# A change to a kernel

A Trainium2 kernel in Tile. Each change is traced through the code before it is run; then its result is given, and at the end why.

## The inputs

From the reference program:

~~~python
D_MODEL = 1024
BATCH = 1
SEQ = 1024
DEPTH = 1
CHUNK = 64
N_PREV_CHUNKS = 8
BAND_CHUNKS = N_PREV_CHUNKS + 1
N_HEADS = 16
HEAD_DIM = 64
D_ATTN = N_HEADS * HEAD_DIM
D_CONV = D_MODEL
CONV_WIDTH = 3
MAX_REL = 256
D_FF = 4 * D_MODEL
N_BRANCHES = 2
EPS = 1e-6
NEG_INF = -1e30
kernel_name = "chunk_causal_hybrid_attn_shortconv_block"
_drawn_inputs = setup_inputs
def setup_inputs(seed: int = 0) -> dict:
    key = jax.random.key(seed)
    ks = jax.random.split(key, 20)
    f32 = jnp.float32
    d_in = 3 * D_ATTN + 3 * D_CONV
    return {
        "x": jax.random.normal(ks[0], (BATCH, SEQ, D_MODEL), f32),
        "norm1_g": 1.0 + 0.05 * jax.random.normal(ks[1], (D_MODEL,), f32),
        "w_in": jax.random.normal(ks[2], (D_MODEL, d_in), f32) * D_MODEL ** -0.5,
        "q_norm_g": 1.0 + 0.05 * jax.random.normal(ks[3], (HEAD_DIM,), f32),
        "k_norm_g": 1.0 + 0.05 * jax.random.normal(ks[4], (HEAD_DIM,), f32),
        "rel_bias": 0.5 * jax.random.normal(ks[5], (N_HEADS, 2 * MAX_REL + 1), f32),
        "conv_w": jax.random.normal(ks[6], (CONV_WIDTH, D_CONV), f32) * CONV_WIDTH ** -0.5,
        "conv_b": 0.02 * jax.random.normal(ks[7], (D_CONV,), f32),
        "w_attn_proj": jax.random.normal(ks[8], (D_ATTN, D_MODEL), f32) * D_ATTN ** -0.5,
        "w_conv_proj": jax.random.normal(ks[9], (D_CONV, D_MODEL), f32) * D_CONV ** -0.5,
        "w_gate": jax.random.normal(ks[10], (D_MODEL, N_BRANCHES * D_MODEL), f32) * D_MODEL ** -0.5,
        "b_gate": 0.02 * jax.random.normal(ks[11], (N_BRANCHES * D_MODEL,), f32),
        "w_out": jax.random.normal(ks[12], (D_MODEL, D_MODEL), f32) * D_MODEL ** -0.5,
        "norm2_g": 1.0 + 0.05 * jax.random.normal(ks[13], (D_MODEL,), f32),
        "w_up": jax.random.normal(ks[14], (D_MODEL, D_FF), f32) * D_MODEL ** -0.5,
        "w_down": jax.random.normal(ks[15], (D_FF, D_MODEL), f32) * D_FF ** -0.5,
    }
def setup_inputs(seed=0):
    import zlib
    import numpy as np
    out = dict(_drawn_inputs(seed))
    spreads = {}
    factors = {'q_norm_g': 8.0, 'k_norm_g': 8.0, 'conv_b': 5.523, 'b_gate': 8.0}
    for name, (base, spread) in spreads.items():
        noise = np.random.default_rng([zlib.crc32(name.encode()), seed]).standard_normal(out[name].shape)
        drawn = base * np.exp(spread * noise) if base else spread * noise
        out[name] = __import__('jax').numpy.asarray(drawn.astype(out[name].dtype))
    for name, factor in factors.items():
        out[name] = (out[name] * factor).astype(out[name].dtype)
    return out
~~~

## The kernel

This version passes the check below.

~~~python
from contextlib import ExitStack
import concourse.bass as bass
import concourse.tile as tile
from concourse import mybir
from concourse._compat import with_exitstack
from concourse.masks import make_identity
F32 = mybir.dt.float32
F32R = mybir.dt.float32r
AF = mybir.ActivationFunctionType
ALU = mybir.AluOpType
AX = mybir.AxisListType
PSUM = bass.MemoryType.PSUM
DRAM = bass.MemoryType.DRAM
P = 128
S = 1024
D = 1024
NH = 16
DH = 64
FF = 4096
NT = S // P
ND = D // P
HC = 512
EPS = 1e-6
NEG = -1e30
C_BG = 0
C_CW = 16
C_CB = 40
C_GQ = 48
C_GK = 49
C_G1 = 50
C_G2 = 58
NSV = 66
@with_exitstack
def block_kernel(ctx, tc, x, xt, wqkv, wcnv, wgate, wcp, wap, wout, wup, wdown,
                 biasw, svec, out):
    nc = tc.nc
    const = ctx.enter_context(tc.tile_pool(name="const", bufs=1))
    apool = ctx.enter_context(tc.tile_pool(name="apool", bufs=2))
    dram = ctx.enter_context(tc.tile_pool(name="dram", bufs=1, space=DRAM))
    psmm = ctx.enter_context(tc.tile_pool(name="psmm", bufs=2, space=PSUM))
    sv = const.tile([P, NSV], F32, name="sv")
    nc.sync.dma_start(sv[:], svec)
    ident = const.tile([P, P], F32, name="ident")
    make_identity(nc, ident)
    ones = const.tile([P, P], F32, name="ones")
    nc.gpsimd.memset(ones[:], 1.0)
    nhalf = const.tile([P, 4], F32, name="nhalf")
    nc.gpsimd.memset(nhalf[:], -0.5)
    gq8 = const.tile([P, 1], F32, name="gq8")
    nc.vector.tensor_scalar(gq8[:], sv[:, C_GQ:C_GQ + 1], DH ** -0.5, None, op0=ALU.mult)
    last = [None]
    def pin(ins):
        if last[0] is not None:
            tc.add_manual_dep(ins.ins, last[0].ins.name, mybir.DependencyInfo(
                mybir.DependencyClass.NoSync, mybir.DependencyReason.DATA), reason="order")
        last[0] = ins
    def matmul(ps, lhsT, rhs, start, stop):
        pin(nc.tensor.matmul(ps, lhsT, rhs, start=start, stop=stop))
    def transpose(o, i):
        pin(nc.tensor.transpose(o, i, ident[:]))
    def split(hi, lo, src, eng=None):
        return (nc.scalar.copy(hi, src),
                (eng or nc.vector).tensor_tensor(lo, src, hi.bitcast(F32), op=ALU.subtract))
    def gate(ins):
        tc.add_manual_dep(ins.ins, last[0].ins.name, mybir.DependencyInfo(
            mybir.DependencyClass.NoSync, mybir.DependencyReason.DATA), reason="order")
        return ins
    def fetch_w(src, shape, name, pool=None):
        raw = (pool or wp[0]).tile([P] + shape, F32, name=f"r_{name}", tag="raw",
                                   bufs=4 if pool else wp[2])
        nc.sync.dma_start(raw[:], src)
        return raw
    def split_w(raw, name, gated=False, eng=None):
        w = wp[0].tile([P, 2] + list(raw.shape[1:]), F32R, name=f"w_{name}", tag="w", bufs=wp[1])
        ins = split(w[:, 0], w[:, 1], raw[:], eng)
        if gated:
            for i in ins:
                gate(i)
        return w
    def load_w(src, shape, name):
        return split_w(fetch_w(src, shape, name), name)
    def load_t(src, name):
        return [load_w(src[u], [4, P], f"{name}_{u}") for u in range(2)]
    def rstd(y, t, v):
        nc.gpsimd.tensor_tensor(y, v, nhalf[:, :v.shape[1]], op=ALU.pow)
        nc.gpsimd.tensor_tensor(t, y, y, op=ALU.mult)
        nc.gpsimd.tensor_tensor(t, t, v, op=ALU.mult)
    turn = [0]
    banks = [(psmm, "mm")] * 2
    def bank(name):
        pool, tag = banks[turn[0] % len(banks)]
        turn[0] += 1
        return pool.tile([P, HC], F32, name=name, tag=tag)
    def t_stages(src, mov, evac, name, order=None):
        st = {}
        def load():
            st["w"] = load_t(src, name)
        def mm(c, kt):
            def go():
                if kt == 0:
                    st[c] = bank(f"ps_{name}_{c}")
                w = st["w"][kt // 4]
                for n, (i, j) in enumerate(((0, 0), (1, 0), (0, 1))):
                    matmul(st[c][:], w[:, i, kt % 4, :], mov[c][:, j, kt, :],
                           kt == 0 and n == 0, kt == ND - 1 and n == 2)
                if kt == ND - 1:
                    evac(c, st[c])
            return go
        return load, [[mm(c, kt) for kt in range(ND)] for c in range(2)]
    def t_layout(*a):
        load, halves = t_stages(*a)
        load()
        for h in halves:
            for f in h:
                f()
    def new_act(name):
        return [apool.tile([P, 2, ND, HC], F32R, name=f"{name}{c}", tag="act") for c in range(2)]
    hT = new_act("hT")
    rr = const.tile([P, 2, NT], F32, name="rr")
    rb = const.tile([P, S], F32, name="rb")
    att = ExitStack()
    a1 = att.enter_context(tc.tile_pool(name="a1", bufs=2))
    wp = (a1, 6, 2)
    attp = ExitStack()
    pst = attp.enter_context(tc.tile_pool(name="pst", bufs=3, space=PSUM))
    pss = attp.enter_context(tc.tile_pool(name="pss", bufs=1, space=PSUM))
    psv = attp.enter_context(tc.tile_pool(name="psv", bufs=1, space=PSUM))
    aoD = [[dram.tile([2, P, HC], F32, name=f"aoD{p}_{c}") for c in range(2)]
           for p in range(NH // 2)]
    gD = [dram.tile([P, S], F32, name=f"gD{t}") for t in range(16)]
    mcD = [dram.tile([P, S], F32, name=f"mcD{t}") for t in range(ND)]
    def row_tile(pool, st):
        xg = pool.tile([P, ND, P], F32, name=f"xt{st}", tag="xt", bufs=3)
        nc.sync.dma_start(xg[:], xt[st])
        nc.vector.tensor_tensor(xg[:], xg[:],
                                sv[:, C_G1:C_G1 + ND].unsqueeze(2).to_broadcast([P, ND, P]),
                                op=ALU.mult)
        so = (st % 4) * P
        h = hT[st // 4]
        split(h[:, 0, :, so:so + P], h[:, 1, :, so:so + P], xg[:])
    def row_scale(pool, sts):
        n, a = len(sts), sts[0]
        w = pool.tile([P, 4, 4], F32, name=f"rw{a}", tag="rw")
        ss, v, y, t = (w[:, i, :n] for i in range(4))
        for st in sts:
            xn = pool.tile([P, D], F32, name=f"xn{st}", tag="xn")
            nc.sync.dma_start(xn[:], x[st * P:(st + 1) * P, :])
            nc.scalar.activation(xn[:], xn[:], AF.Square, accum_out=w[:, 0, st - a:st - a + 1])
        nc.gpsimd.tensor_scalar(v, ss, 1.0 / D, EPS, op0=ALU.mult, op1=ALU.add)
        nc.gpsimd.tensor_scalar(rr[:, 1, a:a + n], v, EPS, None, op0=ALU.mult)
        rstd(y, t, v)
        nc.gpsimd.tensor_scalar(t, t, -0.5, 1.5, op0=ALU.mult, op1=ALU.add)
        nc.gpsimd.tensor_tensor(rr[:, 0, a:a + n], y, t, op=ALU.mult)
    PA = [slice(0, DH), slice(DH, P)]
    class Pair:
        pass
    def qkv_stages(p):
        c = Pair()
        c.ao = [None] * 2
        c.q2, c.k2, c.kk, c.qn = [None] * 2, [None] * 2, [None] * 2, [None] * 2
        c.raw, c.ws = [None] * 4, [None] * 4
        def fetch(u, pool=None):
            c.raw[u] = fetch_w(wqkv[p, u], [2, 384], f"q{p}_{u}", pool)
        def cut(u, gated=True):
            c.ws[u] = split_w(c.raw[u], f"q{p}_{u}", gated)
        def mm(st, dt):
            hf, s4 = st // 4, st % 4
            def go():
                if st == 0 and dt == 0:
                    c.vt = a1.tile([P, NT, 2, 2, DH], F32R, name=f"vt{p}", tag="vt")
                if s4 == 0 and dt == 0:
                    c.qn[hf] = a1.tile([P, 4, 2, P], F32, name=f"qn{p}_{hf}", tag="qn")
                if dt == 0:
                    c.ps = bank(f"psq{p}_{st}")
                def mms(kt, ps, first, end):
                    for i, j in ps:
                        matmul(c.ps[:, :384], hT[hf][:, i, kt, s4 * P:(s4 + 1) * P],
                               c.ws[kt // 2][:, j, kt % 2, :], first and (i, j) == (0, 0),
                               end and (i, j) == (1, 0))
                if p == 0 and st == 0:
                    mms(dt, ((0, 0), (0, 1)), dt == 0, False)
                    if dt == ND - 1:
                        for kt in range(ND):
                            mms(kt, ((1, 0),), False, kt == ND - 1)
                else:
                    mms(dt, ((0, 0), (0, 1), (1, 0)), dt == 0, dt == ND - 1)
                if dt == ND - 1:
                    evac(st, c.ps)
            return go
        def evac(st, ps):
            hf, s4 = st // 4, st % 4
            qk = ps[:, 0:256].rearrange("p (a b) -> p a b", a=4)
            sq = a1.tile([P, 4, DH], F32, name=f"sq{p}_{st}", tag="sq")
            w = a1.tile([P, 4, 4], F32, name=f"qw{p}_{st}", tag="qw")
            ss, v, y, t = (w[:, i, :] for i in range(4))
            nc.scalar.square(sq[:], qk)
            nc.vector.tensor_reduce(ss, sq[:], axis=AX.X, op=ALU.add)
            nc.gpsimd.tensor_scalar(v, ss, 1.0 / DH, rr[:, 1, st:st + 1], op0=ALU.mult, op1=ALU.add)
            rstd(y, t, v)
            nc.gpsimd.tensor_scalar(t, t, -0.5, 1.5, op0=ALU.mult, op1=ALU.add)
            nc.gpsimd.tensor_tensor(y, y, t, op=ALU.mult)
            pv = ps[:, 256:384].rearrange("p (h d) -> p h d", h=2)
            vh, vl = c.vt[:, st, :, 0, :], c.vt[:, st, :, 1, :]
            nc.scalar.activation(vh, pv, AF.Copy, scale=rr[:, 0, st:st + 1])
            nc.vector.scalar_tensor_tensor(vl, pv, rr[:, 0, st:st + 1], vh.bitcast(F32),
                                           op0=ALU.mult, op1=ALU.subtract)
            def normed():
                gate(nc.vector.tensor_tensor(
                    c.qn[hf][:, s4].rearrange("p a (h d) -> p (a h) d", h=2),
                    qk, y.unsqueeze(2).to_broadcast([P, 4, DH]), op=ALU.mult))
            later(QN[0], normed)
        def tr_q(hf):
            def go():
                tq = pst.tile([P, HC], F32, name=f"tq{p}_{hf}", tag="tp")
                for s4 in range(4):
                    transpose(tq[:, s4 * P:(s4 + 1) * P], c.qn[hf][:, s4, 0, :])
                hl = a1.tile([P, 2, HC], F32R, name=f"qh{p}_{hf}", tag="qh", bufs=1)
                nc.scalar.activation(hl[:, 0], tq[:], AF.Copy, scale=gq8[:])
                nc.vector.scalar_tensor_tensor(hl[:, 1], tq[:], gq8[:], hl[:, 0].bitcast(F32),
                                               op0=ALU.mult, op1=ALU.subtract)
                q2 = c.q2[hf] = a1.tile([P, 2, HC], F32R, name=f"q2{p}_{hf}", tag="q2", bufs=3)
                for h in range(2):
                    nc.sync.dma_start(q2[PA[h], h, :].bitcast(F32), hl[PA[h], 0].bitcast(F32))
                    nc.sync.dma_start(q2[PA[1 - h], h, :].bitcast(F32), hl[PA[h], 1].bitcast(F32))
            return go
        def tr_k(hf):
            def go():
                tk = pst.tile([P, HC], F32, name=f"tk{p}_{hf}", tag="tp")
                for s4 in range(4):
                    transpose(tk[:, s4 * P:(s4 + 1) * P], c.qn[hf][:, s4, 1, :])
                kh = a1.tile([P, HC], F32R, name=f"kh{p}_{hf}", tag="kh", bufs=1)
                kk = c.kk[hf] = a1.tile([P, HC], F32R, name=f"kk{p}_{hf}", tag="kk", bufs=3)
                gk = sv[:, C_GK:C_GK + 1]
                nc.scalar.activation(kh[:], tk[:], AF.Copy, scale=gk)
                nc.vector.scalar_tensor_tensor(kk[:], tk[:], gk, kh[:].bitcast(F32),
                                               op0=ALU.mult, op1=ALU.subtract)
                k2 = c.k2[hf] = a1.tile([P, 2, HC], F32R, name=f"k2{p}_{hf}", tag="k2", bufs=3)
                for h in range(2):
                    for o in range(2):
                        nc.sync.dma_start(k2[PA[o], h, :].bitcast(F32), kh[PA[h]].bitcast(F32))
            return go
        tiles = [[mm(st, dt) for dt in range(ND)] for st in range(NT)]
        return c, fetch, cut, tiles, [[tr_q(hf), tr_k(hf)] for hf in range(2)]
    def skip():
        pass
    biast = {}
    def load_bias(p, h):
        if p >= NH // 2:
            return
        bt = biast[p, h] = a2.tile([P, 5 * P], F32, name=f"b{p}_{h}", tag="bias")
        nc.sync.dma_start(bt[:], biasw[2 * p + h])
        nc.gpsimd.memset(bt[0:64, 576:640], NEG)
        nc.gpsimd.memset(bt[64:128, 0:64], NEG)
    def unit_stages(p, c, m, h):
        lo = slice(h * DH, h * DH + DH)
        pr = {}
        def scores(b):
            i = 2 * m + b
            k0, k1 = P * max(0, i - 4), P * (i + 1)
            w = k1 - k0
            qo = (i % 4) * P
            def go():
                sc = pss.tile([P, 2 * HC], F32, name=f"s{p}_{h}_{i}", tag="s")
                q = c.q2[i // 4][:, h, qo:qo + P]
                for f in range(2):
                    a, e = max(k0, f * HC), min(k1, (f + 1) * HC)
                    if a < e:
                        o = f * HC
                        matmul(sc[:, a:e], q, c.k2[f][:, h, a - o:e - o], True, False)
                        matmul(sc[:, a:e], q[lo], c.kk[f][lo, a - o:e - o], False, True)
                pt = a2.tile([P, 5 * P], F32, name=f"p{p}_{h}_{i}", tag="pr", bufs=4)
                sm = a2.tile([P, 3], F32, name=f"sm{p}_{h}_{i}", tag="sm", bufs=4)
                pw = pt[:, :w]
                nc.vector.tensor_tensor_reduce(pw, sc[:, k0:k1], biast[p, h][:, 5 * P - w:], -1.0,
                                               3e38, ALU.add, ALU.min, sm[:, 0:1])
                nc.scalar.activation(pw, pw, AF.Exp, bias=sm[:, 0:1], scale=-1.0,
                                     accum_out=sm[:, 1:2])
                nc.vector.reciprocal(sm[:, 2:3], sm[:, 1:2])
                nc.vector.tensor_scalar(pw, pw, sm[:, 2:3], None, op0=ALU.mult)
                pr[b] = (pt, k0)
                if i == NT - 1:
                    load_bias(p + 1, h)
            return go
        j0 = max(0, 2 * m - 4)
        items = [(j, (0, 1)) for j in range(max(0, 2 * m - 3), 2 * m + 1)]
        if 2 * m - 4 >= 0:
            items.append((2 * m - 4, (0,)))
        items.append((2 * m + 1, (1,)))
        groups, n = [[]], 0
        for it in items:
            if n + len(it[1]) > 4:
                groups.append([])
                n = 0
            groups[-1].append(it)
            n += len(it[1])
        st = {"n": 0}
        def tr(g):
            def go():
                tp = pst.tile([P, HC], F32, name=f"tp{p}_{h}_{m}_{g}", tag="tp")
                n = 0
                for j, bs in groups[g]:
                    for b in bs:
                        src, k0 = pr[b]
                        transpose(tp[:, n * P:(n + 1) * P], src[:, j * P - k0:(j + 1) * P - k0])
                        n += 1
                pt = st[g] = a2.tile([P, 2, HC], F32R, name=f"pt{p}_{h}_{m}_{g}", tag="pt", bufs=3)
                split(pt[:, 0, :n * P], pt[:, 1, :n * P], tp[:, :n * P])
            return go
        def pv(g):
            def go():
                if g == 0:
                    st["av"] = psv.tile([P, 2 * P], F32, name=f"av{p}_{h}_{m}", tag="av")
                av, n = st["av"], 0
                for j, bs in groups[g]:
                    for t in range(2):
                        matmul(av[:, bs[0] * P:(bs[-1] + 1) * P],
                               c.vt[:, j, h].rearrange("p t d -> p (t d)"),
                               st[g][:, t, n * P:(n + len(bs)) * P],
                               st["n"] == 0, st["n"] == 2 * len(items) - 1)
                        st["n"] += 1
                    n += len(bs)
                if g == len(groups) - 1:
                    if m % 2 == 0:
                        c.ao[h] = a2.tile([P, 4 * P], F32, name=f"ao{p}_{h}_{m}", tag="ao", bufs=2)
                    nc.scalar.copy(c.ao[h][:, (m % 2) * 2 * P:(m % 2 + 1) * 2 * P], av[:])
                    if m % 2:
                        for t in range(2):
                            nc.sync.dma_start(aoD[p][m // 2][t, lo, :],
                                                c.ao[h][t * DH:(t + 1) * DH, :])
            return go
        k = len(groups)
        ts = [tr(g) for g in range(k)] + [skip] * (3 - k)
        vs = [pv(g) for g in range(k)] + [skip] * (3 - k)
        return [scores(0), scores(1)], ts, vs
    now = [0]
    due = {}
    def later(n, f):
        due.setdefault(now[0] + n, []).append(f)
    def step():
        now[0] += 1
        for f in due.pop(now[0], []):
            f()
    def weave(main, fill):
        done = 0
        for n, f in enumerate(main):
            f()
            upto = len(fill) * (n + 1) // len(main)
            for g in fill[done:upto]:
                g()
            done = upto
            step()
    def plan_weights(fetch, cut):
        for n, u, f in ((18, 0, fetch), (18, 1, fetch), (28, 0, cut), (36, 1, cut),
                        (38, 2, fetch), (38, 3, fetch), (W2, 2, cut), (W3, 3, cut)):
            later(n, lambda f=f, u=u: f(u))
    W2, W3 = 60, 62
    QN = [7]
    pairs = [qkv_stages(p) for p in range(NH // 2)]
    cur, fetch, cut, tiles, trs = pairs[0]
    with tc.tile_pool(name="ln1", bufs=2) as ln1:
        row_tile(ln1, 0)
        for u in range(4):
            fetch(u, ln1)
        for u in range(4):
            cut(u, False)
        row_tile(ln1, 1)
        row_scale(ln1, [0])
        row_tile(ln1, 2)
        row_scale(ln1, [1, 2])
        plan_weights(*pairs[1][1:3])
        for st in range(NT):
            for n, f in enumerate(tiles[st]):
                f()
                if n == 0:
                    if st + 3 < NT:
                        row_tile(ln1, st + 3)
                    if st in (1, 3, 5):
                        row_scale(ln1, list(range(st + 2, min(st + 4, NT))))
                step()
            if st == 4:
                for f in trs[0]:
                    f()
        QN[0] = 5
    dg = [None]
    def diag(st):
        def go():
            if st == 0:
                dg[0] = a1.tile([P, NT, P], F32, name="dg", tag="qh", bufs=1)
            gate(nc.vector.tensor_scalar(dg[0][:, st, :], ident[:], rr[:, 0, st:st + 1], None,
                                         op0=ALU.mult))
        return go
    def spread_rows(c):
        def go():
            ps = bank(f"rb{c}")
            for s4 in range(4):
                matmul(ps[:, s4 * P:(s4 + 1) * P], ones[:], dg[0][:, 4 * c + s4, :], True, True)
            nc.scalar.copy(rb[:, c * HC:(c + 1) * HC], ps[:])
        return go
    att2 = ExitStack()
    a2 = att2.enter_context(tc.tile_pool(name="a2", bufs=2, side="right"))
    for h in range(2):
        load_bias(0, h)
    def gate_stages(t):
        def ev(c, ps):
            g = a1.tile([P, HC], F32, name=f"gp{t}_{c}", tag="sq")
            nc.vector.tensor_tensor(g[:], ps[:], rb[:, c * HC:(c + 1) * HC], op=ALU.mult)
            nc.sync.dma_start(gD[t][:, c * HC:(c + 1) * HC], g[:])
        load, halves = t_stages(wgate[t], hT, ev, f"g{t}")
        halves[0][0] = (lambda f: lambda: (load(), f()))(halves[0][0])
        return halves[0] + halves[1]
    prev = None
    NG = 4
    for p in range(NH // 2):
        nxt = None
        if p + 1 < NH // 2:
            nxt, fetch, cut, tiles, ntrs = pairs[p + 1]
            if p + 2 < NH // 2:
                plan_weights(*pairs[p + 2][1:3])
            fl = sum(tiles, [])
            fill = (fl[:10] + trs[1][:1] + fl[10:14] + trs[1][1:] + fl[14:42] + ntrs[0][:1]
                    + fl[42:46] + ntrs[0][1:] + fl[46:])
            if p == 0:
                n = fill.index(fl[47])
                fill[n:n] = [diag(st) for st in range(NT)]
                n = fill.index(fl[56])
                fill[n:n] = [spread_rows(0)]
                fill += [spread_rows(1)]
        else:
            gs = sum([gate_stages(t) for t in range(NG)], [])
            fill = gs[:10] + trs[1][:1] + gs[10:14] + trs[1][1:] + gs[14:]
            ntrs = None
        main = []
        for m in range(4):
            for h in range(2):
                u = unit_stages(p, cur, m, h)
                if prev is not None:
                    t, v = prev[1], prev[2]
                    main += [u[0][0], t[0], t[1], u[0][1], t[2], v[0], v[1], v[2]]
                else:
                    main += [u[0][0], skip, skip, u[0][1]] + [skip] * 4
                prev = u
        if nxt is None:
            t, v = prev[1], prev[2]
            main += [t[0], t[1], v[0], t[2], v[1], v[2]]
        weave(main, fill)
        cur, trs = nxt, ntrs
    att2.close()
    attp.close()
    wpool = ctx.enter_context(tc.tile_pool(name="wpool", bufs=2, side="right"))
    psx = ctx.enter_context(tc.tile_pool(name="psx", bufs=6, space=PSUM))
    banks = [(psx, "x")] * 3 + [(psmm, "mm")] + [(psx, "x")] * 3 + [(psmm, "mm")]
    for t in range(NG, 16):
        if t == NG + 2:
            wp = (wpool, 7, 2)
        for f in gate_stages(t):
            f()
    att.close()
    acc = [[None] * 2 for _ in range(ND)]
    with tc.tile_pool(name="bpool", bufs=2) as bpool:
        yc = [bpool.tile([P, 2, ND, HC], F32R, name=f"yc{c}", tag="b") for c in range(2)]
        with tc.tile_pool(name="cv", bufs=1) as cv:
            rb2 = cv.tile([P, S], F32, name="rb2")
            nc.vector.tensor_tensor(rb2[:], rb[:], rb[:], op=ALU.mult)
            for t in range(ND):
                cs = cv.tile([P, S], F32, name=f"cs{t}", tag="cs")
                u = cv.tile([P, S + 2], F32, name=f"u{t}", tag="u")
                y = cv.tile([P, S], F32, name=f"y{t}", tag="y")
                def ev_c(c, ps):
                    cc = slice(c * HC, (c + 1) * HC)
                    nc.vector.tensor_tensor(cs[:, cc], ps[:], rb2[:, cc], op=ALU.mult)
                def ev_x(c, ps):
                    nc.vector.tensor_tensor(u[:, 2 + c * HC:2 + (c + 1) * HC], ps[:],
                                            cs[:, c * HC:(c + 1) * HC], op=ALU.mult)
                def ev_b(c, ps):
                    yy = y[:, c * HC:(c + 1) * HC]
                    nc.vector.tensor_tensor(yy, ps[:], yy, op=ALU.mult)
                    split(yc[c][:, 0, t, :], yc[c][:, 1, t, :], yy)
                t_layout(wcnv[1, t], hT, ev_c, f"c{t}")
                nc.gpsimd.memset(u[:, 0:2], 0.0)
                t_layout(wcnv[2, t], hT, ev_x, f"x{t}")
                cw = [sv[:, C_CW + 8 * j + t:C_CW + 8 * j + t + 1] for j in range(3)]
                nc.vector.tensor_scalar(y[:], u[:, 2:], cw[2], sv[:, C_CB + t:C_CB + t + 1],
                                        op0=ALU.mult, op1=ALU.add)
                for j in (1, 0):
                    nc.vector.scalar_tensor_tensor(y[:], u[:, j:j + S], cw[j], y[:],
                                                   op0=ALU.mult, op1=ALU.add)
                nc.vector.tensor_tensor(y[:], y[:], rb[:], op=ALU.mult)
                t_layout(wcnv[0, t], hT, ev_b, f"b{t}")
        aoT = new_act("aoT")
        with tc.tile_pool(name="mg", bufs=2) as mg:
            for p in range(NH // 2):
                for c in range(2):
                    a = mg.tile([P, 2, HC], F32, name=f"a{p}_{c}", tag="a")
                    nc.sync.dma_start(a[:], aoD[p][c].rearrange("t q s -> q t s"))
                    nc.vector.tensor_tensor(a[:, 0], a[:, 0], a[:, 1], op=ALU.add)
                    split(aoT[c][:, 0, p, :], aoT[c][:, 1, p, :], a[:, 0])
            def gate_of(t, c):
                g = mg.tile([P, HC], F32, name=f"gl{t}_{c}", tag="gl")
                nc.sync.dma_start(g[:], gD[t][:, c * HC:(c + 1) * HC])
                nc.scalar.activation(g[:], g[:], AF.Sigmoid, bias=sv[:, C_BG + t:C_BG + t + 1])
                return g
            for t in range(ND):
                def ev(c, ps, t=t):
                    g = gate_of(ND + t, c)
                    nc.vector.tensor_tensor(g[:], ps[:], g[:], op=ALU.mult)
                    nc.sync.dma_start(mcD[t][:, c * HC:(c + 1) * HC], g[:])
                t_layout(wcp[t], yc, ev, f"cp{t}")
            mT = [bpool.tile([P, 2, ND, HC], F32R, name=f"mT{c}", tag="b") for c in range(2)]
            for t in range(ND):
                def ev(c, ps, t=t):
                    g = gate_of(t, c)
                    mc = mg.tile([P, HC], F32, name=f"mc{t}_{c}", tag="mc")
                    nc.sync.dma_start(mc[:], mcD[t][:, c * HC:(c + 1) * HC])
                    nc.vector.tensor_tensor(g[:], ps[:], g[:], op=ALU.mult)
                    nc.vector.tensor_tensor(g[:], g[:], mc[:], op=ALU.add)
                    split(mT[c][:, 0, t, :], mT[c][:, 1, t, :], g[:])
                t_layout(wap[t], aoT, ev, f"ap{t}")
        h2T = new_act("h2T")
        apl = ctx.enter_context(tc.tile_pool(name="apl", bufs=1, side="right"))
        rb2 = rb
        ssq = [apl.tile([P, HC], F32, name=f"ssq{c}") for c in range(2)]
        for t in range(ND):
            def ev(c, ps, t=t):
                a = acc[t][c] = apl.tile([P, HC], F32, name=f"acc{t}_{c}")
                nc.sync.dma_start(a.rearrange("p (s q) -> p s q", s=4),
                                    xt[4 * c:4 * c + 4, :, t, :].rearrange("s p q -> p s q"))
                nc.vector.tensor_tensor(a[:], ps[:], a[:], op=ALU.add)
                g2 = sv[:, C_G2 + t:C_G2 + t + 1]
                hi = h2T[c][:, 0, t, :]
                nc.scalar.activation(hi, a[:], AF.Copy, scale=g2)
                nc.vector.scalar_tensor_tensor(h2T[c][:, 1, t, :], a[:], g2, hi.bitcast(F32),
                                               op0=ALU.mult, op1=ALU.subtract)
                if t == 0:
                    nc.scalar.square(ssq[c][:], a[:])
                else:
                    sq = apl.tile([P, HC], F32, name=f"sq{t}_{c}", tag="sq2")
                    nc.scalar.square(sq[:], a[:])
                    nc.vector.tensor_tensor(ssq[c][:], ssq[c][:], sq[:], op=ALU.add)
            t_layout(wout[t], mT, ev, f"o{t}")
    def mean_square(c):
        ps = bank(f"ss2_{c}")
        cc = slice(c * HC, (c + 1) * HC)
        matmul(ps[:], ones[:], ssq[c][:], True, True)
        nc.vector.tensor_scalar(rb2[:, cc], ps[:], 1.0 / D, EPS, op0=ALU.mult, op1=ALU.add)
        nc.vector.reciprocal(rb2[:, cc], rb2[:, cc])
    with tc.tile_pool(name="mlp", bufs=2) as mlp:
        NK = FF // 256
        def up(k):
            ut = mlp.tile([P, 2, 2, S], F32R, name=f"ut{k}", tag="ut")
            def ev(f):
                def go(c, ps):
                    q = mlp.tile([P, HC], F32, name=f"rq{k}_{f}_{c}", tag="rq")
                    cc = slice(c * HC, (c + 1) * HC)
                    nc.vector.scalar_tensor_tensor(q[:], ps[:], 0.0, rb2[:, cc],
                                                   op0=ALU.max, op1=ALU.mult)
                    nc.vector.tensor_tensor(q[:], ps[:], q[:], op=ALU.mult)
                    split(ut[:, 0, f, cc], ut[:, 1, f, cc], q[:])
                return go
            s = [t_stages(wup[2 * k + f], h2T, ev(f), f"u{k}_{f}") for f in range(2)]
            for f in range(2):
                s[f][0]()
            for c in range(2):
                for f in range(2):
                    for n, g in enumerate(s[f][1][c]):
                        g()
                        if k == 0 and c == 0 and n == 3:
                            mean_square(f)
            return ut
        def down(k, ut):
            wd = [[load_w(wdown[2 * k + f, n], [4, P], f"d{k}_{f}_{n}") for f in range(2)]
                  for n in range(2)]
            for t in range(ND):
                for c in range(2):
                    ps = bank(f"pd{k}_{t}_{c}")
                    cc = slice(c * HC, (c + 1) * HC)
                    m = 0
                    for f in range(2):
                        for i, j in ((0, 0), (1, 0), (0, 1)):
                            matmul(ps[:], wd[t // 4][f][:, i, t % 4, :], ut[:, j, f, cc],
                                   m == 0, m == 5)
                            m += 1
                    a = acc[t][c]
                    nc.vector.tensor_tensor(a[:], ps[:], a[:], op=ALU.add)
                    if k == NK - 1:
                        nc.sync.dma_start(out[t * P:(t + 1) * P, cc], a[:])
        ut = up(0)
        for k in range(NK):
            nxt = up(k + 1) if k + 1 < NK else None
            down(k, ut)
            ut = nxt
def _layout(inputs):
    import numpy as np
    g = {k: np.asarray(v) for k, v in inputs.items()}
    c = np.ascontiguousarray
    w_in = g["w_in"]
    w = w_in[:, :3072].reshape(4, 2, P, 3, 8, P).transpose(4, 0, 2, 1, 3, 5)
    wqkv = c(w).reshape(8, 4, P, 2, 384)
    def units(a):
        n = a.shape[1] // P
        return c(a.reshape(2, 4, P, n, P).transpose(3, 0, 2, 1, 4))
    wcnv = np.stack([units(w_in[:, 3072 + 1024 * i:4096 + 1024 * i]) for i in range(3)])
    wdown = c(g["w_down"].reshape(32, P, 2, 4, P).transpose(0, 2, 1, 3, 4))
    xt = c(g["x"][0].reshape(8, P, 8, P).transpose(0, 3, 2, 1))
    idx = np.clip(np.arange(P)[:, None] - np.arange(5 * P)[None, :] + 512, -256, 256) + 256
    biasw = c(g["rel_bias"][:, idx])
    sv = np.concatenate([
        g["b_gate"].reshape(16, P).T,
        g["conv_w"].reshape(24, P).T,
        g["conv_b"].reshape(8, P).T,
        np.tile(g["q_norm_g"], 2)[:, None],
        np.tile(g["k_norm_g"], 2)[:, None],
        g["norm1_g"].reshape(8, P).T,
        g["norm2_g"].reshape(8, P).T], axis=1)
    return {
        "x": c(g["x"][0]), "xt": xt, "wqkv": wqkv, "wcnv": c(wcnv), "wgate": units(g["w_gate"]),
        "wcp": units(g["w_conv_proj"]), "wap": units(g["w_attn_proj"]),
        "wout": units(g["w_out"]), "wup": units(g["w_up"]), "wdown": wdown,
        "biasw": biasw, "svec": c(sv),
    }
def kernel(**inputs):
    import concourse.bacc as _bacc
    from concourse.bass_utils import run_bass_kernel_spmd as _run
    nc = _bacc.Bacc("TRN2", target_bir_lowering=False, num_devices=1)
    arrays, args = {}, []
    for name, a in _layout(inputs).items():
        arrays[f"in_{name}_dram"] = a
        args.append(nc.dram_tensor(f"in_{name}_dram", a.shape, mybir.dt.from_np(a.dtype),
                                   kind="ExternalInput").ap())
    args.append(nc.dram_tensor("out_0_dram", (D, S), F32, kind="ExternalOutput").ap())
    with tile.TileContext(nc) as tc:
        block_kernel(tc, *args)
    r = _run(nc, [arrays], core_ids=[0])
    import numpy as np
    return np.ascontiguousarray(r.results[0]["out_0_dram"].T)[None]
~~~

## The check

Each version is built for the chip and then run in the instruction-level simulator with its race detector on. The run must end, and the outputs must be finite and agree with the reference within bounds. A version can fail by a data race, a semaphore race, a deadlock, NaN or inf, wrong values, a read of memory that it has not written, or a refusal by the build. The simulator fills memory that was never written with NaN and refuses most reads of bytes that still belong to an earlier tile. Tile gives a tile its slot at its first write; tiles of one tag take their slots in the order in which the code first writes them, while other ready work may be reordered; a deadlock over slots is found when the kernel is built. The race detector takes semaphore waits and drains, with what follows from them, as order. Queue order serves between TensorE's matmuls and transposes, except in the row-tile case below; on another engine it does not order a compute instruction's write after an earlier compute instruction's read, whatever the distance. It also counts as data races, when nothing orders them, two engines on one PSUM bank and 32-partition quadrant, reads included; two matmuls from different row tiles of one tiling mode into one bank and quadrant; and two Pool instructions in which different Q7 cores both read or both write the same 16 partitions, the cores being counted from each operand's start partition. A wait on an engine's compute instruction covers its earlier compute instructions. Most reads of SBUF or PSUM bytes last written under another tensor's name are refused, padding included.

## Change 1, to the kernel above

~~~diff
--- before.py
+++ after.py
@@ -39,7 +39,7 @@
     dram = ctx.enter_context(tc.tile_pool(name="dram", bufs=1, space=DRAM))
     psmm = ctx.enter_context(tc.tile_pool(name="psmm", bufs=2, space=PSUM))
     sv = const.tile([P, NSV], F32, name="sv")
-    nc.sync.dma_start(sv[:], svec)
+    nc.scalar.dma_start(sv[:], svec)
     ident = const.tile([P, P], F32, name="ident")
     make_identity(nc, ident)
     ones = const.tile([P, P], F32, name="ones")
@@ -67,7 +67,7 @@
         return ins
     def fetch_w(src, shape, name, pool=None):
         raw = (pool or wp[0]).tile([P] + shape, F32, name=f"r_{name}", tag="raw",
-                                   bufs=4 if pool else wp[2])
+                                   bufs=2 if pool else wp[2])
         nc.sync.dma_start(raw[:], src)
         return raw
     def split_w(raw, name, gated=False, eng=None):
@@ -129,15 +129,19 @@
            for p in range(NH // 2)]
     gD = [dram.tile([P, S], F32, name=f"gD{t}") for t in range(16)]
     mcD = [dram.tile([P, S], F32, name=f"mcD{t}") for t in range(ND)]
-    def row_tile(pool, st):
-        xg = pool.tile([P, ND, P], F32, name=f"xt{st}", tag="xt", bufs=3)
-        nc.sync.dma_start(xg[:], xt[st])
-        nc.vector.tensor_tensor(xg[:], xg[:],
-                                sv[:, C_G1:C_G1 + ND].unsqueeze(2).to_broadcast([P, ND, P]),
-                                op=ALU.mult)
+    XB = 4
+    def row_tile(pool, st, parts=1):
+        xg = pool.tile([P, ND, P], F32, name=f"xt{st}", tag="xt", bufs=XB)
         so = (st % 4) * P
         h = hT[st // 4]
-        split(h[:, 0, :, so:so + P], h[:, 1, :, so:so + P], xg[:])
+        n = ND // parts
+        ks = [slice(i * n, (i + 1) * n) for i in range(parts)]
+        for k in ks:
+            nc.sync.dma_start(xg[:, k], xt[st, :, k])
+        for k in ks:
+            g = sv[:, C_G1:C_G1 + ND][:, k].unsqueeze(2).to_broadcast([P, n, P])
+            nc.vector.tensor_tensor(xg[:, k], xg[:, k], g, op=ALU.mult)
+            split(h[:, 0, k, so:so + P], h[:, 1, k, so:so + P], xg[:, k])
     def row_scale(pool, sts):
         n, a = len(sts), sts[0]
         w = pool.tile([P, 4, 4], F32, name=f"rw{a}", tag="rw")
@@ -358,22 +362,23 @@
     pairs = [qkv_stages(p) for p in range(NH // 2)]
     cur, fetch, cut, tiles, trs = pairs[0]
     with tc.tile_pool(name="ln1", bufs=2) as ln1:
-        row_tile(ln1, 0)
+        row_tile(ln1, 0, 2)
         for u in range(4):
-            fetch(u, ln1)
+            fetch(u, ln1 if u < 2 else None)
         for u in range(4):
             cut(u, False)
         row_tile(ln1, 1)
         row_scale(ln1, [0])
         row_tile(ln1, 2)
+        row_tile(ln1, 3)
         row_scale(ln1, [1, 2])
         plan_weights(*pairs[1][1:3])
         for st in range(NT):
             for n, f in enumerate(tiles[st]):
                 f()
                 if n == 0:
-                    if st + 3 < NT:
-                        row_tile(ln1, st + 3)
+                    if st + 4 < NT:
+                        row_tile(ln1, st + 4)
                     if st in (1, 3, 5):
                         row_scale(ln1, list(range(st + 2, min(st + 4, NT))))
                 step()
@@ -420,11 +425,10 @@
             fill = (fl[:10] + trs[1][:1] + fl[10:14] + trs[1][1:] + fl[14:42] + ntrs[0][:1]
                     + fl[42:46] + ntrs[0][1:] + fl[46:])
             if p == 0:
-                n = fill.index(fl[47])
-                fill[n:n] = [diag(st) for st in range(NT)]
-                n = fill.index(fl[56])
-                fill[n:n] = [spread_rows(0)]
-                fill += [spread_rows(1)]
+                for st in range(NT):
+                    fill.insert(fill.index(fl[47 + st]), diag(st))
+                fill.insert(fill.index(fl[58]), spread_rows(0))
+                fill.append(spread_rows(1))
         else:
             gs = sum([gate_stages(t) for t in range(NG)], [])
             fill = gs[:10] + trs[1][:1] + gs[10:14] + trs[1][1:] + gs[14:]
~~~

### Trace

1. The hunks in order.
 - `nc.scalar.dma_start(sv[:], svec)`: the load of `sv` [128, 66] moves from the SP queue to the ACT queue.
 - `fetch_w`: the "raw" tag inside `ln1` goes from 4 to 2 bufs (tiles [128, 2, 384] F32, 3072 B a partition).
 - `row_tile`: tag "xt" goes from 3 to 4 bufs (4096 B each). The load, the scale and the split can be cut along `ND` by `parts`.
 - Prologue: `row_tile(ln1, 0, 2)`; fetches 2 and 3 go to `a1`'s "raw"; `row_tile(ln1, 3)` moves ahead of the loop; the loop fetches `st + 4`.
 - Pair 0 fill: `diag(st)` goes before `fl[47 + st]`, `spread_rows(0)` before `fl[58]` instead of `fl[56]`, and `spread_rows(1)` stays last. This touches `dg` (tag "qh") and PSUM tag "mm" of `psmm`, 2 bufs.

2. The `sv` load. A DMA from ACT is HWDGE, and the Trainium skill's DMA page puts plain loads on SP or ACT. No dtype changes. The readers (`gq8`, `row_tile` and so on) reach `sv` through the tile, so each gets a wait on this DMA. This closes with the single write of `sv`.

3. Space in the prologue. "xt" adds 4096 B and "raw" gives back 2 × 3072 = 6144 B, so `ln1` shrinks by 2048 B. `a1`'s "raw" tag already had 2 bufs holding [2, 384] tiles for pair 1. No growth.

4. Slots of "raw". Fetches 0 and 1 fill `ln1`'s two slots; 2 and 3 fill `a1`'s two. `cut(0..3)` with `gated` False reads all four and frees them. Pair 1's first `fetch` comes by `later(18, ...)` and takes `a1`'s "raw" after `cut(2)` and `cut(3)`. Those depend only on DMAs and on the w slots, of which 4 of 6 are used. There is no loop here.

5. `row_tile` with parts. For st = 0, `n` = 4 and `ks` = 0:4, 4:8. `xt[0, :, 0:4]` is [128, 4, 128], as is `xg[:, 0:4]`. `g` is `sv[:, 50:58][:, 0:4]` broadcast to [128, 4, 128]. The split writes `h[:, 0, 0:4, 0:128]` and plane 1 likewise. The second part covers 4:8, so every byte of row tile 0 is written. With parts = 1 the slice is 0:8, as before. Operands stay in SBUF, F32 or F32R, with the same start partition.

6. Which row tiles get made? Before the loop: 0, 1, 2, 3. In the loop, st = 0..3 gives 4, 5, 6, 7; st = 4 gives 8 < 8, false. Each of the eight is made once, ahead of the tile that reads it. "xt" has 4 slots, and tile 4 takes tile 0's, whose readers are ungated DVE and ACT work. `row_scale` is unchanged: [0], [1, 2], then [3, 4], [5, 6], [7]. Closed.

7. `diag` positions. `dg` is made at `diag(0)`, just before `fl[47]`. The previous "qh" holder is pair 1's `hl` from `ntrs[0][0]`, placed after `fl[41]`; its readers are DMAs. The next "qh" request is pair 1's `trs[1]`, in the next weave, after `spread_rows(1)`. `spread_rows(0)` reads `dg` 0..3, written before `fl[51]`. `dg` is safe in both order and size (4096 B, as `hl`).

8. `spread_rows(0)`: `ps = bank(f"rb{c}")` draws on "mm", two slots. Who holds them at `fl[58]`? `fl[56]` is st = 7, dt = 0, which runs `c.ps = bank(...)` and starts tile psq7; `fl[63]` ends it. So at `fl[58]` psq7 is open. The other slot was given to psq6, which ended at `fl[55]`. Is psq6 free by then?

9. psq6's readers: `evac(6)` issues the square and the two v reads, then `later(QN[0], normed)`. `normed` reads `qk`, a view of psq6, and is wrapped in `gate`, which ties it to `last[0]` at the moment of its emission. QN[0] is 5. The emission times are needed.

10. Fill indices for p = 0. `fl[0:10]` at 0–9, `trs[1][0]` at 10, `fl[10:14]` at 11–14, `trs[1][1]` at 15, `fl[14:42]` at 16–43, `ntrs` at 44, `fl[42:46]` at 45–48, `ntrs` at 49, `fl[46]` at 50. Then `diag(k)` at 51 + 2k and `fl[47 + k]` at 52 + 2k for k = 0..7, so `fl[54]` is at 66. `fl[55]` is 67, `fl[56]` 68, `fl[57]` 69, `spread_rows(0)` 70, `fl[58]` 71, `fl[63]` 76, `spread_rows(1)` 77. Length 78. `main` has 8 units × 8 = 64 entries.

11. `upto = len(fill) * (n + 1) // len(main)` puts item i in the first n with 78(n + 1)//64 > i. Item 67 (`evac(6)`): n = 55. Item 68: n = 56. Item 70 (`spread_rows(0)`): n = 58. `later(5)` from n = 55 fires in the `step()` that closes n = 59. By then `upto` = 78·60//64 = 73, so items through 72, `fl[59]`, are out. `last[0]` is the last matmul of `fl[59]`.

12. The chain. The first matmul of rb0 needs a "mm" slot. psq7's slot is freed only after `fl[63]`, whose matmuls `pin` places behind rb0's. psq6's slot is freed only after `normed(6)`, which is gated on `fl[59]`'s last matmul, also pinned behind rb0's. Both ways out of the wait go through instructions that must follow rb0.

13. Does the same count condemn the old placing? There the order was `fl[55]`, `spread_rows(0)`, `fl[56]`. rb0 took psq5's slot: `normed(5)` comes from `fl[47]`, old item 59, at n = 49, so it is emitted at the close of n = 53, while the spread came at item 68, n = 56. rb0 is freed by the ungated `nc.scalar.copy(rb[...], ps[:])`, and psq7 then reuses that slot while psq6 still waits for `normed(6)`. Never were three tiles live, so the old order agrees with a pass. In the new order psq6, psq7 and rb0 are live together on two slots.

14. Could a reordering break the cycle? `pin` fixes the whole TensorE order and `gate` fixes `normed(6)` behind `fl[59]`; both are recorded dependencies, and `bank` has only `psmm` at this point. No freedom remains.

15. `spread_rows(1)` comes after `fl[63]`: psq7 waits for its `normed`, while psq6 would be free by then. It adds no further fault.

16. Forecast: the prologue edits hold in space, shape and coverage. The move of `spread_rows(0)` into the open psq7 group needs a third "mm" slot with only two, with a cycle through `normed(6)` and `pin`. It is met on every schedule, as a slot deadlock when the kernel is built.

Verdict before the run: it deadlocks (chance of passing: 4 in 100).

### Result

The version deadlocked.

~~~text
DeadlockException: Deadlock detected!
Tile r_q3_0_1608 (needed by I-1609, InstDMACopy from kernel.py::71) is waiting for a slot of tag 'raw' of pool 'a1' (bufs=2); all of that tag's slots are held by r_q2_2_1053, r_q2_3_1055.
Tile b1_1_1326 (needed by I-1327, InstDMACopy from kernel.py::255) is waiting for a slot of tag 'bias' of pool 'a2' (bufs=2); all of that tag's slots are held by b0_1_627, b1_0_1224.
Tile rb0_1309 (needed by I-1310, InstMatmult from kernel.py::58) is waiting for a slot of tag 'mm' of pool 'psmm' (bufs=2); all of that tag's slots are held by psq1_6_1158, psq1_7_1286.
If the tiles on a line above must be live at the same time, raise bufs= for their tag or give some of them another tag.
  line 634, in kernel: with tile.TileContext(nc) as tc:
~~~

## Trying a fix

Step 12 found this. `rb0` waits for a "mm" slot held by `psq1_6` and `psq1_7`; both releases follow rb0's matmuls. The "raw" and "bias" lines are likely consequences behind the pinned order. The repair must request rb0 before `fl[56]` opens `psq1_7`.

~~~diff
--- before.py
+++ after.py
@@ -428,5 +428,5 @@
                 for st in range(NT):
                     fill.insert(fill.index(fl[47 + st]), diag(st))
-                fill.insert(fill.index(fl[58]), spread_rows(0))
+                fill.insert(fill.index(fl[56]), spread_rows(0))
                 fill.append(spread_rows(1))
         else:
~~~

With 78 items, `evac(5)` in `fl[47]` is item 52, emitted at n = 42; `normed(5)` follows at the close of n = 46, gated on a matmul that precedes rb0's. So rb0, now item 68, gets psq5's slot; its ungated copy frees that slot for psq7. `normed(6)` is gated on `fl[59]` and frees rb1's slot. `diag(0)` to `diag(3)` still precede the spread, and no memory is added. The remaining risk is a prologue fault the build deadlock hid. Chance of passing: 90 in 100.

The patched version passed the check.

The patch moves one call, and with it all three waits of the message are gone, so the "raw" and "bias" waits followed from rb0's. No run tested a hunk of change 1 alone, and the patched version was not run on a chip. The count for `evac(5)` in the try is one too low: item 52 is emitted at n = 43, since 78·43//64 is 52 and 78·44//64 is 53, and `normed(5)` follows at the close of n = 47. Its gate is then the last matmul of `pv(2)` of the unit m = 2, h = 0, which `main` runs at n = 47, and it still precedes rb0. The patch cures the fault and gives up only the delay from `fl[56]` to `fl[58]`. "The repair must request rb0 before `fl[56]` opens" is false: after `fl[63]`, psq6's slot is free, and `pst` has "tp" slots that ungated evacuations free.

## Why change 1 failed

The rule is in the code: recorded orders plus too few slots make a cycle. `pin` orders every matmul, `gate` ties a deferred reader to the latest one, and tag "mm" has `bufs=2`. A tile requested inside another tile's accumulation therefore cannot wait for a slot whose reader is gated on a later matmul.

Before the change the spread stood at a tile boundary. It took a slot whose deferred reader was already emitted, and the ungated `nc.scalar.copy` gave that slot back.

On a chip. The build stops while the instructions are being ordered, so no program exists and nothing reaches a chip.

The trace in hindsight. The forecast was right, and by the right cause. Steps 8 to 12 decided it and hold, and so does the account of the old placing in step 13. The run of the patched version agrees with that account: with the `diag` calls still spread out, the spread before `fl[56]` passed.

Step 7 is incomplete where it says that the readers of `hl` are DMAs: the ungated `nc.vector.scalar_tensor_tensor` that forms `hl[:, 1]` also reads `hl[:, 0]`. The step's conclusion stays as it was.

The message bears out step 14: no reordering escaped the cycle. The trace did not name the "raw" and "bias" waits, which follow from this one. No step rested on left-out lines.

To carry over. When a helper that takes a PSUM slot is moved into another tile's accumulation, count the tiles of that tag live there, including ones whose last reader is deferred by a step count and gated on the latest matmul. If they exceed `bufs` and the matmuls are pinned in order, look for a cycle through that reader.
